# Conv, attention, mixture-of-experts and pooling layers with split-precision matrix products

A Trainium2 kernel in Tile, and a series of changes to it. Each change is traced through the code, then its result is given.

`Stream` brings weight units from DRAM in the order of use: `nc.sync` loads them into `rawp` tiles, `h` rounds each into a high part on the scalar engine, and `l` subtracts that on the vector engine to give a low part. `cur` hands the two parts of the unit at `pos` to the matmuls, `adv` drops them, and `native` units such as the band are used raw. `mm3` adds three products of high and low parts in a PSUM bank, and the residual stays in `self.x`. Large activations share the six slots of tag `b8`, and `overflow` serves experts with more than 128 tokens in a conditional block that depends on a count read at run time. The framework derives the semaphores from the tiles' accesses and gives a slot to its next tile once the earlier tile's last reader is done.

## The inputs

The reference program's inputs, by name, type and shape:

~~~text
x: float32 [1, 256, 1024]
mix_norm: float32 [2, 1024]
ffn_norm: float32 [2, 1024]
conv_w_in: float32 [1, 1024, 2048]
conv_b_in: float32 [1, 2048]
conv_w_dw: float32 [1, 31, 1024]
conv_b_dw: float32 [1, 1024]
conv_ln_g: float32 [1, 1024]
conv_ln_b: float32 [1, 1024]
conv_w_out: float32 [1, 1024, 1024]
conv_b_out: float32 [1, 1024]
kv_norm: float32 [1024]
w_kvf: float32 [1024, 2064]
b_f: float32 [16]
w_q: float32 [1, 1024, 1024]
w_o: float32 [1, 1024, 1024]
ffn_w_gate: float32 [1, 1024, 2816]
ffn_w_up: float32 [1, 1024, 2816]
ffn_w_down: float32 [1, 2816, 1024]
router_w: float32 [1, 1024, 8]
router_b: float32 [1, 8]
moe_w_gate: float32 [1, 8, 1024, 2816]
moe_w_up: float32 [1, 8, 1024, 2816]
moe_w_down: float32 [1, 8, 2816, 1024]
final_norm: float32 [1024]
pool_w_2: float32 [1, 4, 256, 256]
pool_b_2: float32 [1, 4, 256]
pool_scale_2: float32 [1, 1024]
attn_w_qkv_2: float32 [1, 1024, 1536]
attn_b_qkv_2: float32 [1, 1536]
attn_sinks_2: float32 [1, 16]
attn_w_o_2: float32 [1, 1024, 1024]
norm_mix_2: float32 [2, 1024]
norm_ffn_2: float32 [2, 1024]
ffn_w_in_2: float32 [2, 1024, 5632]
ffn_conv_w_2: float32 [2, 3, 5632]
ffn_conv_b_2: float32 [2, 5632]
ffn_w_out_2: float32 [2, 2816, 1024]
norm_f_2: float32 [1024]
~~~

## The kernel

This version passes the check below. Parts that the changes do not touch are left out, as marked.

~~~python
import numpy as np
import concourse.bass as bass
import concourse.tile as tile
from concourse import mybir
F32 = mybir.dt.float32
F32R = mybir.dt.float32r
I32 = mybir.dt.int32
AF = mybir.ActivationFunctionType
ALU = mybir.AluOpType
AX = mybir.AxisListType
PSUM = bass.MemoryType.PSUM
P = 128
S = 256
D = 1024
NT = D // P
FF = 2816
NP_FF = FF // 256
EPS = 1e-6
NEG = -1.0e30
NE = 8
EXP_UNITS = 33
TAPS = 31
HEAD_SCALE = 0.125
PE_TAPS = (0, 0, 7, 15)
ACT_TAPS = (9, 14, 11, 9)
AHEAD = ((9, 14), (10, 11), (3, 4))
RAW_BUFS = 6
HIGH_BUFS = 4
LOW_BUFS = 3
VECS = ["gm0", "gf0", "gkv", "gm1", "gf1", "gfin", "hm0", "hf0", "hm1", "hf1", "hfin"]
CONST_A = [(n, 8) for n in VECS] + [
    ("cbin", 16), ("cwdw", 8 * TAPS), ("cbdw", 8), ("lng", 8), ("lnb", 8), ("cbo", 8),
    ("ident", 128), ("one", 128)]
CONST_B = [("pb", 8), ("psc", 8), ("bq", 8), ("bk", 2), ("sink", 16),
# ... lines 35 to 37 left out
CONST_C = [("bv", 256), ("dist", 384)]
def offsets(layout):
    off, n = {}, 0
    for name, w in layout:
        off[name] = (n, w)
        n += w
    return off, n
OFF_A, NA = offsets(CONST_A)
OFF_B, NB = offsets(CONST_B)
OFF_C, NC = offsets(CONST_C)
QPERM = [h for i in range(4) for h in (i, 4 + i)] + [h for i in range(4) for h in (8 + i, 12 + i)]
# ... lines 49 to 52 left out
def unit_plan():
# ... lines 54 to 57 left out
    for p in range(4):
        u.append(("conv", "row", "conv_w_out", 256 * p))
    def ffn(ph, gate, up, g0, u0, down):
        for p in range(NP_FF):
            u.append((ph, "col", gate, g0 + 256 * p))
# ... lines 63 to 99 left out
PLAN = unit_plan()
def moe_unit(e, c, part):
    return e * EXP_UNITS + 6 * c + part
# ... lines 103 to 113 left out
BAND = -1
def consumption(phases):
    order = []
    base = {}
    for i, (ph, *_r) in enumerate(PLAN):
        base.setdefault(ph, i)
    for ph in ("conv", "ffn", "att", "moe", "pool", "ffa", "at2", "ffb"):
        if ph not in phases:
            continue
        idx = [i for i, r in enumerate(PLAN) if r[0] == ph]
        if ph == "moe":
            order += [base["moe"] + k for k in moe_order()]
        elif ph == "pool":
            order += [BAND] + idx
        else:
            order += idx
    return order, base
# ... lines 131 to 175 left out
BANDS = (0, 258, 518, 782, 1054)
# ... lines 177 to 184 left out
def shape_constants():
# ... lines 186 to 196 left out
    out["lt8"] = np.tile((e[None, :] < e[:, None]).reshape(1, 64), (P, 2))
    return {k: np.ascontiguousarray(v, dtype=np.float32) for k, v in out.items()}
def pack_consts(I):
    def vec(v):
        return np.asarray(v).reshape(-1, P).T
    def rep(v):
        v = np.asarray(v).reshape(1, -1)
        return np.broadcast_to(v, (P, v.shape[1]))
# ... lines 205 to 231 left out
def pack(I):
    I = {k: np.asarray(v) for k, v in I.items()}
    ca, cb, cc = pack_consts(I)
    x = np.ascontiguousarray(I["x"][0].reshape(S, NT, P).transpose(2, 1, 0))
    return {"xt": x, "band": band_constants(), "ca": ca, "cb": cb, "cc": cc, "ws": pack_weights(I)}
class Stream:
    def __init__(self, nc, pools, ws, band, order, native):
        self.nc, self.ws, self.band, self.order, self.native = nc, ws, band, order, native
        self.rawp, self.hp, self.lp = pools
        self.raw, self.hi, self.lo = {}, {}, {}
        self.nload = self.nh = self.nl = self.pos = 0
        self.beyond, self.spare, self.lent = set(), [], False
        self.rooms, self.over = {}, 0
    def load(self, room=None):
        i = self.nload
        if i >= len(self.order):
            return
        t = room
        if t is None:
            t = self.rawp.tile([P, 2048], F32, name="raw")
        else:
            self.beyond.add(i)
        if self.order[i] < 0:
            self.nc.sync.dma_start(out=t[:, 0:BANDS[4]], in_=self.band)
        else:
            self.nc.sync.dma_start(out=t, in_=self.ws[self.order[i]])
        self.raw[i] = t
        self.nload += 1
    def load_halves(self, between):
        for i in range(2):
            self.raw[i] = self.rawp.tile([P, 2048], F32, name="raw")
        for m in range(2):
            for i in range(2):
                w = slice(1024 * m, 1024 * m + 1024)
                self.nc.sync.dma_start(out=self.raw[i][:, w], in_=self.ws[self.order[i], :, w])
                if m == 0 and i == 0:
                    between()
        self.nload = 2
    def fill(self):
        while self.nload < len(self.order):
            if len(self.raw.keys() - self.beyond) < RAW_BUFS:
                self.load()
            elif self.spare:
                self.load(self.spare.pop(0))
            else:
                break
    def lend(self, tiles):
        self.spare, self.lent = list(tiles), True
        self.fill()
    def back(self):
        self.spare, self.lent = [], False
    def h(self, most=9):
        while most and self.nh < min(len(self.order), self.pos + HIGH_BUFS + self.over):
            i = self.nh
            if i not in self.native:
                if i not in self.raw:
                    break
                most -= 1
                own = self.rooms.get(i)
                self.hi[i] = own() if own else self.hp.tile([P, 2048], F32R, name="wh")
                self.nc.scalar.activation(out=self.hi[i], in_=self.raw[i], func=AF.Copy)
            self.nh += 1
    def l(self, most=9):
        while most and self.nl < min(self.nh, self.pos + LOW_BUFS + self.over):
            i = self.nl
            if i not in self.native:
                most -= 1
                raw = self.raw.pop(i)
                own = self.rooms.get(i)
                t = self.lo[i] = own() if own else self.lp.tile([P, 2048], F32R, name="wl")
                self.nc.vector.tensor_tensor(out=t, in0=raw, in1=self.hi[i].bitcast(F32), op=ALU.subtract)
                if self.lent and i in self.beyond:
                    self.spare.append(raw)
            self.nl += 1
        self.fill()
    def cur(self, ahead=0):
        i = self.pos + ahead
        return (self.raw[i], None) if i in self.native else (self.hi[i], self.lo[i])
    def adv(self):
        i = self.pos
        if i in self.native:
            self.raw.pop(i)
        else:
            self.hi.pop(i)
            self.lo.pop(i)
        self.pos += 1
        self.fill()
    def done(self):
        self.adv()
        self.h()
        self.l()
ALL = ("conv", "ffn", "att", "moe", "pool", "ffa", "at2", "ffb")
def emit(tc, A, phases=ALL):
    from contextlib import ExitStack
    with ExitStack() as ctx:
        Builder(tc, A, phases, ctx).run()
class Builder:
    def __init__(self, tc, A, phases, ctx):
# ... lines 330 to 332 left out
        self.cp = ep(tc.tile_pool(name="consts", bufs=1))
        self.rawp = ep(tc.tile_pool(name="rawp", bufs=RAW_BUFS))
        self.hp = ep(tc.tile_pool(name="hp", bufs=HIGH_BUFS))
        self.lp = ep(tc.tile_pool(name="lp", bufs=LOW_BUFS))
        self.b8 = ep(tc.tile_pool(name="b8", bufs=6))
        self.wk = ep(tc.tile_pool(name="wk", bufs=2))
        self.sm = ep(tc.tile_pool(name="sm", bufs=3))
        self.dram = ep(tc.tile_pool(name="dram", bufs=1, space=bass.MemoryType.DRAM))
        self.ps = ep(tc.tile_pool(name="ps", bufs=4, space=PSUM))
        ep(tc.manual_schedule())
        self.x = self.cp.tile([P, NT, S], F32, name="x")
        self.ca = self.cp.tile([P, NA], F32, name="ca")
        self.cb = self.cp.tile([P, NB], F32, name="cb")
        nv = 8 * len(VECS)
        nc.sync.dma_start(out=self.ca[:, 0:nv], in_=A["ca"][:, 0:nv])
        for b in range(2):
            nc.sync.dma_start(out=self.x[:, 4 * b:4 * b + 4, :], in_=A["xt"][:, 4 * b:4 * b + 4, :])
        order, self.base = consumption(phases)
        native = {i for i, o in enumerate(order) if o == BAND or PLAN[o][2] == "conv_w_in"}
        self.st = Stream(nc, (self.rawp, self.hp, self.lp), A["ws"], A["band"], order, native)
        for i, o in enumerate(order):
            if o != BAND and PLAN[o][1] == "pool":
                self.st.rooms[i] = lambda: self.big(F32R, "pw")
        self.st.load_halves(lambda: nc.sync.dma_start(out=self.ca[:, nv:NA], in_=A["ca"][:, nv:NA]))
        self.st.fill()
        nc.sync.dma_start(out=self.cb, in_=A["cb"])
        self.ident = self.c("ident")
        self.one = self.c("one")
        self.identr = self.cp.tile([P, P], F32R, name="identr")
        self.cmaskr = self.cp.tile([P, P], F32R, name="cmaskr")
        self.dummy = self.cp.tile([P, 1], F32, name="dummy")
        nc.gpsimd.memset(self.dummy, 0.0)
        self.loaded = False
    def table(self, func):
        self.nc.scalar.activation(out=self.dummy, in_=self.dummy, func=func)
    def c(self, name, i=0, n=None):
        if name in OFF_A:
            t, (o, w) = self.ca, OFF_A[name]
        elif name in OFF_C:
            t, (o, w) = self.cc, OFF_C[name]
        else:
            t, (o, w) = self.cb, OFF_B[name]
        if n is None:
            return t[:, o:o + w]
        return t[:, o + i:o + i + n]
    def big(self, dt, name):
        return self.b8.tile([P, 2048], dt, name=name, tag="b8")
    def bank(self, tag, dt=F32):
        return self.ps.tile([P, 512], dt, name="ps_" + tag, tag=tag)
    def mm(self, out, lhsT, rhs, start, stop):
        self.nc.tensor.matmul(out, lhsT, rhs, start=start, stop=stop, skip_group_check=True)
    def mm3(self, out, lh, ll, rh, rl, start, stop):
        self.mm(out, lh, rh, start, False)
        self.mm(out, lh, rl, False, False)
        self.mm(out, ll, rh, False, stop)
    def unit_B(self, tag, xs, fresh=False):
        H, L = self.st.cur()
        ps = self.bank(tag)
        steps = [(m, k) for k in range(NT) for m in range(2)] if fresh else [(m, k) for m in range(2) for k in range(NT)]
        for m, k in steps:
            o = ps[:, m * S:(m + 1) * S]
            w = slice(k * 256 + m * P, k * 256 + m * P + P)
            a = slice(k * S, (k + 1) * S)
            self.mm3(o, H[:, w], L[:, w], xs[0][:, a], xs[1][:, a], k == 0 and not (fresh and m), k == NT - 1)
        return ps
    def acc_new(self):
        return [self.bank("acc") for _ in range(4)]
    def unit_down(self, acc, acts, first, last, tiles=range(NT)):
        units = [self.st.cur(i) for i in range(len(acts))]
        for j in tiles:
            o = acc[j // 2][:, (j % 2) * S:(j % 2 + 1) * S]
            for i, (xh, xl) in enumerate(acts):
                H, L = units[i]
                for m in range(2):
                    w = slice(m * 1024 + j * P, m * 1024 + j * P + P)
                    a = slice(m * S, (m + 1) * S)
                    self.mm3(o, H[:, w], L[:, w], xh[:, a], xl[:, a],
                             first and i == 0 and m == 0 and j % 2 == 0, last and i == len(acts) - 1 and m == 1)
    def unit_down_rows(self, acc, acts, last, ts=range(2)):
        units = [self.st.cur(i) for i in range(len(acts))]
        for t in ts:
            for q in range(2):
                for i, (xh, xl) in enumerate(acts):
                    H, L = units[i]
# ... lines 417 to 421 left out
    def rows_of_x(self, acc):
        for j in range(NT):
            for t in range(2):
                self.mm(acc[2 * t + j // 4][:, (j % 4) * P:(j % 4) * P + P], self.x[:, j, t * P:t * P + P],
                        self.ident, j % 4 == 0, False)
    def parts(self):
        t = self.wk.tile([P, 1024], F32R, name="parts", tag="y4", bufs=3)
        return t[:, 0:512], t[:, 512:1024]
    def split(self, src, h, l):
        self.nc.scalar.activation(out=h, in_=src, func=AF.Copy)
        self.nc.vector.tensor_tensor(out=l, in0=src, in1=h.bitcast(F32), op=ALU.subtract)
    def rows(self, t, b):
        return t[:, b * 512:(b + 1) * 512]
    def x2(self, b):
        return self.x[:, 2 * b:2 * b + 2, :].rearrange("p a s -> p (a s)")
    def sum_mm(self, ps, col, sq, b, first, last):
        for jj in range(2):
            for t in range(2):
                self.mm(ps[:, col + 2 * t:col + 2 * t + 2],
                        sq[:, jj * S + t * P:jj * S + t * P + P], self.one[:, 0:2],
                        first and b == 0 and jj == 0 and t == 0, last and b == 3 and jj == 1 and t == 1)
    def sums(self, total):
        ps = self.bank("g")
        for t in range(2):
            self.mm(ps[:, 2 * t:2 * t + 2], total[:, t * P:t * P + P], self.one[:, 0:2], True, True)
        return ps[:, 0:4:2]
    def plus(self, t, u):
        self.nc.vector.tensor_tensor(out=t, in0=t, in1=u, op=ALU.add)
        return t
    def fold(self, t):
        return self.plus(t[:, 0:S], t[:, S:2 * S])
    def rstd(self, ss):
        v = self.sm.tile([P, 2], F32, name="v")
        self.nc.vector.tensor_scalar(v, ss, 1.0 / D, EPS, op0=ALU.mult, op1=ALU.add)
        return self.rsqrt(v)
    def stats(self, total):
        return self.rstd(self.sums(total))
    def rsqrt(self, v, n=2):
        nc = self.nc
        yi = self.sm.tile([P, n], I32, name="yi", tag="yi%d" % n)
        nc.vector.tensor_scalar(yi, v.bitcast(I32), 1, None, op0=ALU.logical_shift_right)
        y = self.sm.tile([P, n], F32, name="y0", tag="y0%d" % n)
        nc.vector.tensor_scalar(y.bitcast(I32), yi, -1, 0x5F3759DF, op0=ALU.mult, op1=ALU.add)
        for _ in range(3):
            y = self.newton(v, y, n)
        return y
    def rsqrt_act(self, v, n=2):
        nc = self.nc
        w = self.sm.tile([P, n], F32, name="rv", tag="yi%d" % n)
        nc.vector.reciprocal(out=w, in_=v)
        y = self.sm.tile([P, n], F32, name="y0", tag="y0%d" % n)
        nc.scalar.activation(out=y, in_=w, func=AF.Sqrt)
        return self.newton(v, y, n)
    def newton(self, v, y, n):
        nc = self.nc
        a = self.sm.tile([P, n], F32, name="na", tag="na%d" % n)
        nc.vector.tensor_tensor(out=a, in0=y, in1=y, op=ALU.mult)
        b = self.sm.tile([P, n], F32, name="nb", tag="nb%d" % n)
        nc.vector.scalar_tensor_tensor(b, a, -0.5, v, op0=ALU.mult, op1=ALU.mult)
        y2 = self.sm.tile([P, n], F32, name="ny", tag="ny%d" % n)
        nc.vector.scalar_tensor_tensor(y2, b, 1.5, y, op0=ALU.add, op1=ALU.mult)
        return y2
    def bcast(self, r, name="rb", tag="g"):
        return self.bcast_out(self.bcast_mm(r, tag), name)
    def bcast_mm(self, r, tag):
        ps = self.bank(tag)
        for t in range(2):
            self.mm(ps[:, t * P:(t + 1) * P], r[:, t:t + 1].to_broadcast([P, P]), self.ident, True, True)
        return ps
    def bcast_out(self, ps, name="rb"):
        rb = self.wk.tile([P, S], F32, name=name, tag="rb")
        self.nc.scalar.activation(out=rb, in_=ps[:, :S], func=AF.Copy)
        return rb
    def rb2(self, rb):
        return rb[:, None, :].to_broadcast([P, 2, S])
    def v2(self, t):
        return t.rearrange("p (a s) -> p a s", a=2)
    def square(self, b):
        sq = self.wk.tile([P, 512], F32, name="sq", tag="w1", bufs=4)
        self.nc.scalar.activation(out=sq, in_=self.x2(b), func=AF.Square)
        return sq
    def gained_h(self, b, gain, xs):
        for j in (2 * b, 2 * b + 1):
            self.nc.scalar.activation(out=xs[0][:, j * S:(j + 1) * S], in_=self.x[:, j, :], func=AF.Copy,
                                      scale=self.c(gain, j, 1))
    def gained_l(self, b, gain, xs):
        for j in (2 * b, 2 * b + 1):
            w = slice(j * S, (j + 1) * S)
            self.nc.vector.scalar_tensor_tensor(xs[1][:, w], self.x[:, j, :], self.c(gain, j, 1),
                                                xs[0][:, w].bitcast(F32), op0=ALU.mult, op1=ALU.subtract)
# ... lines 512 to 541 left out
    def conv(self):
        nc, st = self.nc, self.st
        W = TAPS - 1 + S
# ... lines 545 to 557 left out
        def emit(fs, n=99):
            while fs and n:
                fs.pop(0)()
                n -= 1
        def product(ps, unit, m, x, ks=range(NT)):
            for k in ks:
                w = m * 1024 + k * P
                self.mm(ps[:, m * S:(m + 1) * S], unit[:, w:w + P], x[:, k * S:(k + 1) * S], k == 0, k == NT - 1)
# ... lines 566 to 569 left out
            def one(k):
                for m in range(2):
                    i = m * n + k
                    nc.scalar.activation(out=dg[:, i * P:(i + 1) * P], in_=self.ident, func=AF.Copy,
                                         scale=self.c("cwdw", (2 * p + m) * TAPS + k0 + k, 1))
# ... lines 575 to 586 left out
        def out(p, m):
            return cc[:, (2 * p + m) * S:(2 * p + m + 1) * S]
        def glu(p, gps, aps, up, m):
            w = slice(m * S, (m + 1) * S)
            t = self.wk.tile([P, S], F32, name="gs")
            g, a = gps[:, w], aps[:, w]
            if p == 0:
                nc.vector.tensor_tensor(out=t, in0=g, in1=rb, op=ALU.mult)
                a = self.wk.tile([P, S], F32, name="us")
# ... lines 596 to 600 left out
        def tap_act(p, up, i):
            k = PE_TAPS[p] + i
            d = self.rows(cc, p) if i == 0 else self.wk.tile([P, 512], F32, name="pr", tag=("sg", "us")[i % 2])
# ... lines 604 to 622 left out
        def taps_add(p, *banks):
            for ps in banks:
                nc.vector.tensor_tensor(out=self.rows(cc, p), in0=self.rows(cc, p), in1=ps, op=ALU.add)
        def padded():
            up = self.wk.tile([P, 2 * W], F32, name="up", tag="w1", bufs=4)
            for m in range(2):
                nc.gpsimd.memset(up[:, m * W:m * W + TAPS - 1], 0.0)
            return up
        def token_sums(ps, col, tile, start, stop):
            for jj in range(2):
                for t in range(2):
                    self.mm(ps[:, col + 2 * t:col + 2 * t + 2], tile[:, jj * S + t * P:jj * S + t * P + P],
                            self.one[:, 0:2], start and jj + t == 0, stop and jj + t == 2)
        sq = {}
        def centre(b):
            nc.vector.tensor_tensor(out=self.v2(self.rows(cc, b)), in0=self.v2(self.rows(cc, b)),
                                    in1=self.rb2(mub), op=ALU.subtract)
        def squares(b):
            sq[b] = self.wk.tile([P, 512], F32, name="csq", tag="y4", bufs=3)
            nc.scalar.activation(out=sq[b], in_=self.rows(cc, b), func=AF.Square)
        def steps(p, up, done=0):
            def both(i):
                k = k0 + i
                for m, kk in ((0, k + done), (1, k)):
                    if kk < TAPS:
                        tap(p, up, m, kk)
# ... lines 649 to 704 left out
        mean = self.sm.tile([P, 2], F32, name="mu")
# ... lines 706 to 732 left out
        for col, t in ((0, self.rows(cc, 3)), (4, sq[3])):
            half = self.wk.tile([P, S], F32, name="half", tag="rb")
# ... lines 735 to 739 left out
        d = self.sm.tile([P, 2], F32, name="dmu")
        nc.vector.tensor_scalar(d, ss[:, 0:4:2], 1.0 / D, None, op0=ALU.mult)
        v = self.sm.tile([P, 2], F32, name="v")
        nc.vector.tensor_scalar(v, ss[:, 4:8:2], 1.0 / D, EPS, op0=ALU.mult, op1=ALU.add)
        d2 = self.sm.tile([P, 2], F32, name="dmu2")
# ... lines 745 to 752 left out
        def low(b):
            nc.vector.tensor_tensor(out=self.rows(sl, b), in0=self.rows(cc, b),
                                    in1=self.rows(sh, b).bitcast(F32), op=ALU.subtract)
# ... lines 756 to 780 left out
    def ffn(self, xs, total, conv=None, rows=None):
# ... lines 782 to 784 left out
        def scaled(ps, name):
            t = self.wk.tile([P, 512], F32, name=name)
# ... lines 787 to 790 left out
        def convolved(ps, tile0, name):
            W = S + 2
            up = self.wk.tile([P, 2 * W], F32, name="cu", tag="w1", bufs=4)
# ... lines 794 to 796 left out
            o = self.wk.tile([P, 512], F32, name=name)
# ... lines 798 to 810 left out
        def gate_out(p, gps):
            t = scaled(gps, "gs") if conv is None else convolved(gps, 22 + 2 * p, "gs")
            sg = self.wk.tile([P, 512], F32, name="sg")
            nc.scalar.activation(out=sg, in_=t, func=AF.Silu)
            return sg
        pend = []
        for p in range(NP_FF):
            gps = self.unit_B("g", xs, p == 0)
            st.adv()
            if p:
                sg = gate_out(p, gps)
                ups = self.unit_B("g", xs)
            else:
                r = self.stats(total)
                st.l()
                ups = self.unit_B("g", xs)
                rb = self.bcast(r)
                sg = gate_out(p, gps)
            st.adv()
            u = scaled(ups, "us") if conv is None else convolved(ups, 2 * p, "us")
            nc.vector.tensor_tensor(out=u, in0=u, in1=sg, op=ALU.mult)
            ah, al = self.parts()
            nc.scalar.activation(out=ah, in_=u, func=AF.Copy)
            if len(pend) == 2:
                if acc is None:
                    acc = self.acc_new()
                    if rows:
# ... lines 838 to 856 left out
    def unit_A(self, ps, xs, t, k0, nk, n, first, last):
        H, L = self.st.cur()
        for k in range(nk):
            a = slice((k0 + k) * S + t * P, (k0 + k) * S + t * P + P)
            w = slice(k * n, (k + 1) * n)
            self.mm3(ps, xs[0][:, a], xs[1][:, a], H[:, w], L[:, w], first and k == 0, last and k == nk - 1)
    def scaled_rows(self, ps, dst, rb):
        self.nc.vector.tensor_tensor(out=self.v2(dst), in0=self.v2(ps), in1=self.rb2(rb), op=ALU.mult)
    def gates_f(self, xs, rb, wfh, wfl):
# ... lines 866 to 871 left out
        z = self.wk.tile([16, S], F32, name="fz", tag="w1", bufs=4)
        nc.vector.tensor_tensor(out=z, in0=ps[:16, :S], in1=rb[:16, :], op=ALU.mult)
        nc.vector.tensor_scalar(z, z, self.c("bf")[:16, :], None, op0=ALU.add)
        e = self.wk.tile([16, S], F32, name="fe", tag="w1", bufs=4)
# ... lines 876 to 880 left out
    def gates_cum_a(self, lt):
# ... lines 882 to 885 left out
        ls = self.sm.tile([P, 32], F32, name="fl", bufs=1)
        nc.vector.tensor_copy(out=ls, in_=ps[:, 0:32])
        return ls
    def gates_cum_b(self, ls):
# ... lines 890 to 897 left out
        cq = self.sm.tile([P, 32], F32, name="cq", bufs=1)
# ... lines 899 to 903 left out
        ct = self.wk.tile([16, S], F32, name="ct", tag="w1", bufs=4)
        nc.vector.tensor_copy(out=ct, in_=pt[:16, :S])
        dram = self.dram.tile([16, S], F32, name="cdram")
        nc.gpsimd.dma_start(out=dram, in_=ct)
        return cq, dram
    def gates_rows(self, dram, pair):
        t = self.wk.tile([P, 512], F32, name="ck", tag=("us", "sg")[pair % 2])
        src = dram[2 * pair:2 * pair + 2, :].rearrange("h s -> (h s)")[None, :].to_broadcast([P, 512])
        self.nc.gpsimd.dma_start(out=t, in_=src)
        return t
    def att_scores(self, q, qo, kt, ko, g, bias, top, low, sinks=None):
# ... lines 915 to 924 left out
        def maxima(i):
            m = tops[i] = self.sm.tile([P, 2], F32, name="mx", bufs=4)
# ... lines 927 to 929 left out
            def last():
                nm = m if sinks is None else top(4 * g + i, m)
                dens[i] = self.softmax_exp(ss[i], nm, None if sinks is None else sinks[:, 4 * g + i:4 * g + i + 1])
            yield last
        def quotients(i):
# ... lines 935 to 937 left out
            rd = self.sm.tile([P, 2], F32, name="rd", bufs=4)
# ... lines 939 to 956 left out
    def softmax_exp(self, s, nm, sink):
        nc = self.nc
        d = self.sm.tile([P, 2], F32, name="den", bufs=4)
# ... lines 960 to 964 left out
        if sink is not None:
            es = self.sm.tile([P, 2], F32, name="es", bufs=4)
# ... lines 967 to 985 left out
    def att1(self, upd):
        nc, st = self.nc, self.st
        wfh = self.sm.tile([P, 128], F32R, name="wfh", bufs=1)
        wfl = self.sm.tile([P, 128], F32R, name="wfl", bufs=1)
        self.split(self.c("wf"), wfh, wfl)
        nc.scalar.activation(out=self.identr, in_=self.ident, func=AF.Copy)
        nc.scalar.activation(out=self.cmaskr, in_=self.c("cmask"), func=AF.Copy)
        kv, total = self.residual(upd, "gkv")
        kt = self.big(F32, "kt")
        v = self.big(F32, "v")
        v3 = v.rearrange("p (t n) -> p t n", t=2)
        mx = (self.big(F32R, "mxh"), self.big(F32R, "mxl"))
        pss = []
        for p in range(4):
            pss.append(self.unit_B("g", kv, p == 0))
            st.adv()
            if p == 0:
                r = self.stats(total)
                st.l()
                continue
            if p == 1:
                rb = self.bcast(r)
                self.scaled_rows(pss[0], self.rows(kt, 0), rb)
            if p == 2:
                ls = self.gates_cum_a(lt)
            if p == 3:
                cq, dram = self.gates_cum_b(ls)
            self.scaled_rows(pss[p], self.rows(kt, p), rb)
            st.h()
            st.l()
            if p == 1:
                lt = self.gates_f(kv, rb, wfh, wfl)
            if p in (1, 2):
                for b in (0, 1) if p == 1 else (2, 3):
# ... lines 1020 to 1033 left out
        def q_unit(g, tag):
            ps = self.unit_B("g", mx)
            st.adv()
            q = self.wk.tile([P, 512], F32, name="gs")
# ... lines 1038 to 1040 left out
        def bias(h, ps):
            for c0 in (0, S):
                self.mm(ps[:, c0:c0 + P], self.identr, self.cmaskr, False, True)
            s = self.wk.tile([P, 384], F32, name="s", tag="w1", bufs=4)
# ... lines 1045 to 1058 left out
    def att_core(self, order, q_unit, v_unit, scores, values):
        st = self.st
        q, ss, pts, os, acc = {}, {}, {}, {}, None
        for what in order:
# ... lines 1063 to 1076 left out
            elif what[0] == "t":
                pts[g] = []
                for i in range(4):
                    if i % 2 == 0:
                        pair = self.wk.tile([P, 768], F32, name="pt", tag="y4", bufs=3)
# ... lines 1082 to 1095 left out
        return acc
    def ahead(self):
        if not self.loaded:
            self.st.lend([self.big(F32, "ahead") for _ in range(2)])
        self.loaded = True
    def router(self, upd, gather_start):
# ... lines 1102 to 1104 left out
        rw = self.sm.tile([P, 64], F32, name="rwg", bufs=1)
# ... lines 1106 to 1110 left out
        ss = self.sm.tile([P, 4], F32, name="ss", bufs=1)
        v = self.sm.tile([P, 2], F32, name="v")
        for b in range(4):
# ... lines 1114 to 1125 left out
            for t in range(2):
                sq = self.wk.tile([P, 512], F32, name="sq", tag="w1", bufs=4)
# ... lines 1128 to 1139 left out
        lg = self.sm.tile([P, 16], F32, name="lg", bufs=1)
# ... lines 1141 to 1143 left out
        def rows(q, t):
            return slice(1024 * t + 512 * q, 1024 * t + 512 * q + 512)
# ... lines 1146 to 1148 left out
        def low(q):
            for t in range(2):
                w = rows(q, t)
                nc.vector.scalar_tensor_tensor(hl[:, w], hps[t, q], r[:, t:t + 1], hh[:, w].bitcast(F32),
                                               op0=ALU.mult, op1=ALU.subtract)
        sel = self.sm.tile([P, 16], F32, name="sel", bufs=1)
        gate = self.sm.tile([P, 16], F32, name="gate", bufs=1)
        c = self.wk.tile([P, 512], F32, name="cmp", tag="gs")
        c1, c2, rank = c[:, 0:128], c[:, 128:256], c[:, 256:272]
        l3 = lg.rearrange("p (t a) -> p t a", t=2)
        def m8(c):
            return c.rearrange("p (t a b) -> p t a b", t=2, a=8)
# ... lines 1161 to 1178 left out
        pos = self.sm.tile([P, 16], F32, name="pos", bufs=1)
# ... lines 1180 to 1182 left out
        cnt = self.sm.tile([P, 9], I32, name="cnt", bufs=1)
# ... lines 1184 to 1186 left out
        def gates():
            for t in range(2):
                l = lg[:, 8 * t:8 * t + 8]
                nm = self.sm.tile([P, 1], F32, name="rm", bufs=2)
                nc.vector.tensor_reduce(out=nm, in_=l, op=ALU.max, axis=AX.X, negate=True)
                ex = self.sm.tile([P, 8], F32, name="ex", bufs=2)
                nc.scalar.activation(out=ex, in_=l, func=AF.Exp, bias=nm)
                d = self.sm.tile([P, 1], F32, name="rden", bufs=2)
                nc.vector.scalar_tensor_tensor(ex, ex, 1.0, sel[:, 8 * t:8 * t + 8], op0=ALU.mult, op1=ALU.mult,
                                               accum_out=d)
                rd = self.sm.tile([P, 1], F32, name="rrd", bufs=2)
# ... lines 1198 to 1200 left out
    def moe(self, upd):
# ... lines 1202 to 1204 left out
        def gather_start(p, sel, pos):
            m = self.wk.tile([P, 512], F32R, name="selm", tag="us")
# ... lines 1207 to 1227 left out
        def gather_step(p, b):
            ps = self.bank("acc")
            gather_mm(p, b, ps, (0, 1))
            gather_out(p, b, ps)
        def gates_pos(e):
            sg = self.wk.tile([P, S], F32, name="sgt", tag="w1", bufs=4)
# ... lines 1234 to 1238 left out
        def gates_T(sg):
# ... lines 1240 to 1242 left out
            g = self.sm.tile([P, 1], F32, name="gsl", bufs=2)
            o = self.wk.tile([P, S], F32R, name="selT", tag="rb")
# ... lines 1245 to 1247 left out
        def outputs(yps, g):
            h = self.wk.tile([P, 1024], F32R, name="yh", tag="y4", bufs=3)
            ls = []
            for q in range(2):
                w = slice(512 * q, 512 * q + 512)
                l = self.wk.tile([P, 512], F32R, name="yl", tag="w1", bufs=4)
                nc.scalar.activation(out=h[:, w], in_=yps[q], func=AF.Copy, scale=g)
                nc.vector.scalar_tensor_tensor(l, yps[q], g, h[:, w].bitcast(F32), op0=ALU.mult, op1=ALU.subtract)
                ls.append(l)
            return h, ls
        def scatter_mm(y, selT, b):
            ps = self.bank("acc")
            h, ls = y
            for jj in range(2):
                j = 2 * b + jj
                o = ps[:, jj * S:(jj + 1) * S]
                self.mm(o, h[:, j * P:(j + 1) * P], selT, True, False)
                self.mm(o, ls[j // 4][:, (j % 4) * P:(j % 4 + 1) * P], selT, False, True)
            return ps
        def scatter(y, selT):
            for b in range(4):
                self.plus(self.x2(b), scatter_mm(y, selT, b))
        def unit_rows(ps, xh, xl, e):
            for u in range(2):
                H, L = st.cur()
# ... lines 1273 to 1295 left out
        def down(ah, al, e, c, ahead=True):
            nonlocal yps
            if c == 0:
                yps = [self.bank("acc") for _ in range(2)]
            nm = 4 if c < 5 else 2
            for u in range(nm // 2):
                H, L = st.cur()
                for mm in range(2):
                    m = 2 * u + mm
                    a = slice(m * P, (m + 1) * P)
                    first = c == 0 and m == 0
                    last = c == 5 and m == nm - 1
                    for q in range(2):
                        w = slice(mm * 1024 + q * 512, mm * 1024 + q * 512 + 512)
                        self.mm3(yps[q], ah[:, a], al[:, a], H[:, w], L[:, w], first, last)
                if ahead:
                    st.done()
                else:
                    st.adv()
                    if u == 0 and c < 5:
                        st.over = 1
                        st.h(1)
                        st.l(1)
            if c == 5:
                todo.append((outputs(yps, sgT[e][1]), sgT[e][0]))
        def transposed(a, n):
            ps = self.bank("acc")
            for m in range(n // P):
                nc.tensor.transpose(ps[:, m * P:(m + 1) * P], a[:, m * P:(m + 1) * P], self.ident)
            h, l = self.parts()
            self.split(ps[:, :n], h[:, :n], l[:, :n])
            return h, l
        sgT = {}
        for i, (e, c) in enumerate(seq):
            n = 512 if c < 5 else 256
            xh, xl, _m = xg[e // 2]
            gps = self.bank("g")
            unit_rows(gps, xh, xl, e)
            g = self.wk.tile([P, 512], F32, name="gs")
            nc.scalar.activation(out=g[:, :n], in_=gps[:, :n], func=AF.Silu)
            if act is not None:
                ah, al = transposed(*act)
# ... lines 1338 to 1357 left out
            else:
                ups = gps[:, n:2 * n]
            a = self.wk.tile([P, 512], F32, name="sg")
            nc.vector.tensor_tensor(out=a[:, :n], in0=ups, in1=g[:, :n], op=ALU.mult)
            st.h()
            st.l()
            if act is not None:
                down(ah, al, *seq[i - 1], ahead=i < len(seq) - 1)
            else:
                gates()
                self.pool_begin()
                self.pos2 = self.sm.tile([P, 16], F32, name="pos2", bufs=1)
                nc.vector.tensor_scalar(self.pos2, pos, -float(P), None, op0=ALU.add)
                self.most = nc.values_load(self.cnt[0:1, 8:9], min_val=0, max_val=S)
            act = (a, n)
        ah, al = transposed(*act)
        st.h(1)
        st.l(1)
        down(ah, al, *seq[-1], ahead=False)
        self.overflow(hh, hl, sel, gate, pos)
        y, w = todo.pop()
        return self.last_scatter(lambda b: scatter_mm(y, w, b))
    def last_scatter(self, mm):
        pss = {}
        def begin(b):
            pss[b] = mm(b)
        def upd(b):
            if b not in pss:
                begin(b)
            self.plus(self.x2(b), pss[b])
        upd.begin = begin
        return upd
    def overflow(self, hh, hl, sel, gate, pos):
        nc, tc, ws = self.nc, self.tc, self.A["ws"]
        iota = self.c("iota")
        pos2 = self.pos2
        ci = self.cnt
        base = self.base["moe"]
        ow, used = [self.big(F32, "ow") for _ in range(2)], []
        def expert(e):
            m = self.wk.tile([P, S], F32R, name="selm", tag="us")
            sg = self.wk.tile([P, S], F32, name="sgt", tag="w1", bufs=4)
# ... lines 1400 to 1405 left out
            xg = self.wk.tile([P, 1024], F32, name="xg2", tag="y4", bufs=3)
# ... lines 1407 to 1423 left out
            sgT = self.wk.tile([P, S], F32, name="sgT", tag="rb")
            nc.vector.tensor_copy(out=sgT, in_=ps[:, :S])
            yps = [self.bank("acc") for _ in range(2)]
            def unit(c, part):
                w = ow[len(used) % 2]
                used.append(w)
                src = ws[bass.ds(e * EXP_UNITS + (base + 6 * c + part), 1), :, :].rearrange("o p n -> (o p) n")
                nc.sync.dma_start(out=w, in_=src)
                return w
            for c in range(6):
                n = 512 if c < 5 else 256
                res = []
                for which in range(2 if c < 5 else 1):
                    ps = self.bank("g")
                    for u in range(2):
                        w = unit(c, which * 2 + u)
                        for k in range(4):
                            kk = u * 4 + k
                            self.mm(ps, xg[:, kk * P:(kk + 1) * P], w[:, k * 512:(k + 1) * 512],
                                    kk == 0, kk == NT - 1)
                    res.append(ps)
                up = res[1] if c < 5 else res[0][:, n:2 * n]
                g = self.wk.tile([P, 512], F32, name="gs")
# ... lines 1447 to 1451 left out
                a = self.wk.tile([P, 512], F32, name="sg")
# ... lines 1453 to 1460 left out
            y = self.wk.tile([P, 1024], F32, name="y", tag="y4", bufs=3)
# ... lines 1462 to 1474 left out
    def pool_begin(self):
        nc = self.nc
        self.gg = self.sm.tile([P, 8], F32, name="gg", bufs=1)
        self.og = self.sm.tile([P, 16], F32, name="og", bufs=1)
        self.pbs = self.sm.tile([P, 8], F32, name="pbs", bufs=1)
# ... lines 1480 to 1484 left out
    def pool(self, upd0):
# ... lines 1486 to 1489 left out
        H, L = st.cur(1)
        xh, xl = self.big(F32R, "xh"), self.big(F32R, "xl")
        ss = self.bank("acc")
        zps, sqs = [], []
        def squares(b):
            for m in range(2):
                j = 2 * b + m
                for t in range(2):
                    self.mm(ss[:, 2 * t:2 * t + 2], sqs[b][:, m * S + t * P:m * S + t * P + P],
                            self.og[:, 2 * j:2 * j + 2], j + t == 0, j == NT - 1)
        def mixed(b):
            ps = self.bank("g")
            for t in range(2):
                for k in range(2):
                    a = slice((2 * b + k) * S + t * P, (2 * b + k) * S + t * P + P)
                    w = slice((2 * b + k) * 256, (2 * b + k) * 256 + 256)
                    self.mm3(ps[:, t * S:(t + 1) * S], xh[:, a], xl[:, a], H[:, w], L[:, w], k == 0, k == 1)
            zps.append(ps)
        def lows(b):
            for j in (2 * b, 2 * b + 1):
                w = slice(j * S, (j + 1) * S)
                nc.vector.scalar_tensor_tensor(xl[:, w], self.x[:, j, :], self.gg[:, j:j + 1],
                                               xh[:, w].bitcast(F32), op0=ALU.mult, op1=ALU.subtract)
        st.over = 2
        if upd0 is not None:
            for i in range(3):
                upd0.begin(i)
        for b in range(4):
            if upd0 is not None:
                upd0(b)
            for j in (2 * b, 2 * b + 1):
                nc.scalar.activation(out=xh[:, j * S:(j + 1) * S], in_=self.x[:, j, :], func=AF.Copy,
                                     scale=self.gg[:, j:j + 1])
            sqs.append(self.square(b))
            if b:
                lows(b - 1)
            squares(b)
            if b == 0 and upd0 is not None:
                upd0.begin(3)
            if b == 1:
                mixed(0)
        lows(3)
        st.h(1)
        st.l(1)
        v = self.sm.tile([P, 4], F32, name="vv")
        nc.vector.tensor_scalar(v[:, 0:2], ss[:, 0:4:2], 1.0 / D, EPS, op0=ALU.mult, op1=ALU.add)
        nc.vector.tensor_scalar(v[:, 2:4], ss[:, 1:4:2], 1.0 / D, None, op0=ALU.mult)
        nc.vector.scalar_tensor_tensor(v[:, 2:4], v[:, 0:2], EPS, v[:, 2:4], op0=ALU.mult, op1=ALU.add)
        r = self.rsqrt(v, 4)
        for b in (1, 2, 3):
            mixed(b)
        z = self.big(F32, "z")
        outs = []
        rps = self.bcast_mm(r, "acc")
        for b in range(4):
            for t in range(2):
# ... lines 1546 to 1548 left out
                else:
                    nc.scalar.activation(out=o, in_=i, func=AF.Copy, scale=r[:, 2 + t:3 + t])
            ps = self.bank("acc")
            c, n = BANDS[b], P + (2 << b)
# ... lines 1553 to 1557 left out
            if b == 1:
                rb1 = self.bcast_out(rps)
        st.over = 0
        st.adv()
        st.adv()
        mix = {}
        def mixer(b):
            mix[b] = self.wk.tile([P, 512], F32, name="mix", tag="y4", bufs=3)
            for m in range(2):
                j = 2 * b + m
                nc.scalar.activation(out=mix[b][:, m * S:(m + 1) * S], in_=outs[b][:, m * S:(m + 1) * S],
                                     func=AF.Identity, scale=self.c("psc", j, 1), bias=self.pbs[:, j:j + 1])
        def normed(b):
            for j in (2 * b, 2 * b + 1):
                nc.vector.scalar_tensor_tensor(self.x[:, j, :], self.x[:, j, :], self.c("gfin", j, 1), rb1,
                                               op0=ALU.mult, op1=ALU.mult)
        def upd(b):
            if b < 3:
                mixer(b + 1)
            self.plus(self.x2(b), mix[b])
            if b < 2:
                normed(b + 2)
# ... lines 1580 to 1583 left out
    def att2(self, upd):
        nc, st = self.nc, self.st
        self.cc = self.big(F32, "cc")
        nc.sync.dma_start(out=self.cc[:, 0:NC], in_=self.A["cc"][:, 0:NC])
        xs, total = self.residual(upd, "hm1")
        kt = self.big(F32, "kt")
        v = self.big(F32, "v")
        v3 = v[:, 0:512].rearrange("p (t n) -> p t n", t=2)
        bq8 = self.sm.tile([P, 8], F32, name="bq8", bufs=1)
        nc.vector.tensor_scalar(bq8, self.c("bq"), HEAD_SCALE, None, op0=ALU.mult)
        ps = self.unit_B("g", xs, True)
        st.adv()
        r = self.stats(total)
        st.l()
# ... lines 1598 to 1604 left out
        def v_unit():
            ps = self.bank("acc")
            for t in range(2):
                self.unit_A(ps[:, t * S:(t + 1) * S], xs, t, 0, NT, 256, True, True)
            st.adv()
            for t in range(2):
                nc.vector.scalar_tensor_tensor(v3[:, t, :], ps[:, t * S:(t + 1) * S], r[:, t:t + 1], self.c("bv"),
                                               op0=ALU.mult, op1=ALU.add)
        def q_unit(u, tag):
# ... lines 1614 to 1617 left out
            q = self.wk.tile([P, 512], F32, name="gs")
# ... lines 1619 to 1626 left out
        def bias(i, ps):
            h = QPERM[i]
            slope = 2.0 ** (-8.0 / 16 * (h + 1))
            s = self.wk.tile([P, 384], F32, name="s", tag="w1", bufs=4)
            nc.vector.scalar_tensor_tensor(s, dist, -slope, ps[:, 0:384], op0=ALU.mult, op1=ALU.add)
            return s
        def top(i, m):
            nm = self.sm.tile([P, 2], F32, name="nm", bufs=4)
            nc.vector.tensor_scalar(nm, m, sinks[:, i:i + 1], -1.0, op0=ALU.max, op1=ALU.mult)
            return nm
# ... lines 1637 to 1639 left out
    def final_begin(self):
        self.hrow = self.big(F32, "hrow")
        self.nc.gpsimd.dma_start(out=self.hrow[:, 0:D], in_=self.A["cc"][:, NC:NC + D])
    def final(self, t, acc):
        nc = self.nc
        ss = self.sm.tile([P, 2], F32, name="mu")
        if t == 0:
            self.table(AF.Sqrt)
        for q in range(2):
            sq = self.wk.tile([P, 512], F32, name="sq", tag="w1", bufs=4)
            nc.scalar.activation(out=sq, in_=acc[q], func=AF.Square, accum_out=ss[:, q:q + 1])
        v = self.sm.tile([P, 2], F32, name="v")
# ... lines 1652 to 1654 left out
        for q in range(2):
            o = self.wk.tile([P, 512], F32, name="o", tag=("us", "sg")[q])
# ... lines 1657 to 1688 left out
def kernel(**inputs):
# ... lines 1690 to 1694 left out
    A = {n: nc.dram_tensor(n, a.shape, mybir.dt.from_np(a.dtype), kind="ExternalInput").ap()
         for n, a in arrays.items()}
    A["out"] = nc.dram_tensor("out", (S, D), F32, kind="ExternalOutput").ap()
# ... lines 1698 to 1702 left out
~~~

## The check

Each version is built for the chip and then run in the instruction-level simulator with its race detector on. The run must end, and the outputs must be finite and agree with the reference within bounds. A version can fail by a data race (a PSUM bank conflict among them), a semaphore race, a deadlock, NaN or inf, wrong values, a read of memory that it has not written, or a refusal by the build. The simulator fills memory that was never written with NaN and refuses most reads of bytes that still belong to an earlier tile. Tile gives a tile its slot at its first write; tiles of one tag take their slots in the order in which the code first writes them, while other ready work may be reordered; a deadlock over slots is found when the kernel is built.

## Change 1, to the kernel above

~~~diff
--- before.py
+++ after.py
@@ -385,15 +385,18 @@
         self.mm(out, lh, rh, start, False)
         self.mm(out, lh, rl, False, False)
         self.mm(out, ll, rh, False, stop)
-    def unit_B(self, tag, xs, fresh=False):
+    def unit_B(self, tag, xs):
         H, L = self.st.cur()
         ps = self.bank(tag)
-        steps = [(m, k) for k in range(NT) for m in range(2)] if fresh else [(m, k) for m in range(2) for k in range(NT)]
-        for m, k in steps:
+        for m in range(2):
             o = ps[:, m * S:(m + 1) * S]
-            w = slice(k * 256 + m * P, k * 256 + m * P + P)
-            a = slice(k * S, (k + 1) * S)
-            self.mm3(o, H[:, w], L[:, w], xs[0][:, a], xs[1][:, a], k == 0 and not (fresh and m), k == NT - 1)
+            for k in range(NT):
+                w = slice(k * 256 + m * P, k * 256 + m * P + P)
+                a = slice(k * S, (k + 1) * S)
+                if L is None:
+                    self.mm(o, H[:, w], xs[0][:, a], k == 0, k == NT - 1)
+                else:
+                    self.mm3(o, H[:, w], L[:, w], xs[0][:, a], xs[1][:, a], k == 0, k == NT - 1)
         return ps
     def acc_new(self):
         return [self.bank("acc") for _ in range(4)]
@@ -815,7 +818,7 @@
             return sg
         pend = []
         for p in range(NP_FF):
-            gps = self.unit_B("g", xs, p == 0)
+            gps = self.unit_B("g", xs)
             st.adv()
             if p:
                 sg = gate_out(p, gps)
@@ -997,7 +1000,7 @@
         mx = (self.big(F32R, "mxh"), self.big(F32R, "mxl"))
         pss = []
         for p in range(4):
-            pss.append(self.unit_B("g", kv, p == 0))
+            pss.append(self.unit_B("g", kv))
             st.adv()
             if p == 0:
                 r = self.stats(total)
@@ -1312,10 +1315,6 @@
                     st.done()
                 else:
                     st.adv()
-                    if u == 0 and c < 5:
-                        st.over = 1
-                        st.h(1)
-                        st.l(1)
             if c == 5:
                 todo.append((outputs(yps, sgT[e][1]), sgT[e][0]))
         def transposed(a, n):
@@ -1591,7 +1590,7 @@
         v3 = v[:, 0:512].rearrange("p (t n) -> p t n", t=2)
         bq8 = self.sm.tile([P, 8], F32, name="bq8", bufs=1)
         nc.vector.tensor_scalar(bq8, self.c("bq"), HEAD_SCALE, None, op0=ALU.mult)
-        ps = self.unit_B("g", xs, True)
+        ps = self.unit_B("g", xs)
         st.adv()
         r = self.stats(total)
         st.l()
~~~

The change makes `unit_B` finish one column half before the other, adds a path for `L` equal to `None`, drops its `fresh` argument, and removes the `st.over = 1` block from `down`. Two things are to be checked: whether the first half's sums survive the second half's `start` matmul in the same bank, and whether both parts of the pool unit are written before `pool` calls `st.cur(1)`.

Each half is `ps[:, m * S:(m + 1) * S]`, 256 of the bank's 512 fp32 columns. Half 0 issues all 8 values of `k`, 24 matmuls, before half 1 issues its matmul with `start`. The Trainium skill's page "PSUM — Partial Sum Buffer" states that such a matmul clears the written bits of the whole bank and leaves the data. No matmul returns to half 0 afterwards, so its sums stay, and half 1 begins on cleared bits and overwrites. `L` is `None` only for `native` units.

Call the last expert unit N; the band is N+1 and the pool unit N+2. `down` takes two units for `c < 5` and one for `c == 5`. The `st.h()` and `st.l()` before the last but one `down` run at position N-2 and leave `nh` = N+2 and `nl` = N+1.

That `down` moves `pos` to N with `over` 0. `st.h(1)`, limit N+4, then writes the high part of N+2. `st.l(1)`, limit N+3, passes the native band and writes the low part. The last `down` advances to N+1, where `st.cur(1)` finds both.

Verdict: it passes the check.

Result: the version passed the check.

## Change 2, on top of change 1

~~~diff
--- before.py
+++ after.py
@@ -1315,6 +1315,10 @@
                     st.done()
                 else:
                     st.adv()
+                    if u == 0 and c < 5:
+                        st.over = 1
+                        st.h(1)
+                        st.l(1)
             if c == 5:
                 todo.append((outputs(yps, sgT[e][1]), sgT[e][0]))
         def transposed(a, n):
@@ -1392,7 +1396,6 @@
         pos2 = self.pos2
         ci = self.cnt
         base = self.base["moe"]
-        ow, used = [self.big(F32, "ow") for _ in range(2)], []
         def expert(e):
             m = self.wk.tile([P, S], F32R, name="selm", tag="us")
             sg = self.wk.tile([P, S], F32, name="sgt", tag="w1", bufs=4)
@@ -1424,8 +1427,7 @@
             nc.vector.tensor_copy(out=sgT, in_=ps[:, :S])
             yps = [self.bank("acc") for _ in range(2)]
             def unit(c, part):
-                w = ow[len(used) % 2]
-                used.append(w)
+                w = self.big(F32, "ow")
                 src = ws[bass.ds(e * EXP_UNITS + (base + 6 * c + part), 1), :, :].rearrange("o p n -> (o p) n")
                 nc.sync.dma_start(out=w, in_=src)
                 return w
~~~

The change restores the early `st.h(1)` and `st.l(1)` in `down`, and gives each weight load in `overflow` its own `ow` tile instead of alternating between two. Two things are to be checked: whether every `ow` tile can get a `b8` slot while `hh`, `hl` and both `pw` tiles are live, and whether the `pw` tiles written in `down` find free `b8` slots.

`unit` now calls `self.big(F32, "ow")` for every load, so the 33 weight units of one expert are 33 tiles of tag `b8`, where the version it starts from used two. Their loads on `nc.sync` need nothing that the body computes, only a slot. `overflow` is a conditional block, scheduled as one unit: no outside instruction can run inside it to release a slot, so the slots that its body takes for its own tiles must be free at its start.

Call the last expert unit N and the pool unit N+2. In `down`, at `pos` N-1 with `over` 1, `h(1)` has the limit N+4 and `l(1)` N+3. Both reach N+2 and write two `pw` tiles through `rooms`. These get slots beside `hh` and `hl`: the last `unit_rows`, which reads the gathered inputs, stands before this `down`.

At the block, `hh`, `hl` and two `pw` hold four of six slots, and the body uses more than the two left. `overflow` itself takes `hh` and `hl`. The `pw` tiles are read by `mixed` in `pool`, behind the block: it also reads `xh` and `xl`, which come after the `ow` tiles in `b8`. The block waits for their slots, and they wait for the block: a deadlock.

Verdict: it deadlocks.

Result: the version deadlocked.

~~~text
DeadlockException: Deadlock detected!
Tile ow_10656 (needed by I-10571, BassTileConditionalBlock from kernel.py::1471) is waiting for a slot of tag 'b8' of pool 'b8' (bufs=6); only 4 of that tag's slots are held (by hh_4476, hl_4477, pw_10522, pw_10524), but this control-flow block can't start until as many are free as its body uses.
If the tiles on a line above must be live at the same time, raise bufs= for their tag or give some of them another tag.
  line 1699, in kernel: with _tile.TileContext(nc) as tc:
~~~

## Change 3, on top of change 1

~~~diff
--- before.py
+++ after.py
@@ -1315,6 +1315,10 @@
                     st.done()
                 else:
                     st.adv()
+                    if u == 0 and c < 5:
+                        st.over = 1
+                        st.h(1)
+                        st.l(1)
             if c == 5:
                 todo.append((outputs(yps, sgT[e][1]), sgT[e][0]))
         def transposed(a, n):
@@ -1424,8 +1428,7 @@
             nc.vector.tensor_copy(out=sgT, in_=ps[:, :S])
             yps = [self.bank("acc") for _ in range(2)]
             def unit(c, part):
-                w = ow[len(used) % 2]
-                used.append(w)
+                w = self.big(F32, "ow")
                 src = ws[bass.ds(e * EXP_UNITS + (base + 6 * c + part), 1), :, :].rearrange("o p n -> (o p) n")
                 nc.sync.dma_start(out=w, in_=src)
                 return w
@@ -1561,7 +1564,7 @@
         st.adv()
         mix = {}
         def mixer(b):
-            mix[b] = self.wk.tile([P, 512], F32, name="mix", tag="y4", bufs=3)
+            mix[b] = self.wk.tile([P, 512], F32, name="mix", tag="w1", bufs=4)
             for m in range(2):
                 j = 2 * b + m
                 nc.scalar.activation(out=mix[b][:, m * S:(m + 1) * S], in_=outs[b][:, m * S:(m + 1) * S],
~~~

The change restores the early conversions in `down`, allocates an `ow` tile per weight load in `overflow`, and moves `mix` from tag `y4` to tag `w1`. Two things are to be checked: whether each `ow` tile can get a `b8` slot beside the live `hh`, `hl` and `pw` tiles, and whether four `w1` slots suffice for `mix` together with the other `w1` tiles written while it is live.

The two tiles of `ow, used = [self.big(F32, "ow") for _ in range(2)], []` are no longer written, so they take no slot. Every call of `unit` makes its own `ow` tile in `b8`, 33 for one expert, and its load on `nc.sync` depends on nothing but a slot. The body therefore uses more than two slots. In front of it, the restored lines in `down` run `h(1)` and `l(1)` with `over` 1 and put the pool unit's high and low parts into two `pw` tiles. With `hh` and `hl` that makes four of six slots held, two free.

The `mix` tiles come later: `upd(b)` writes `mix[b + 1]` before it reads `mix[b]`, so two are live at a time. All these writes lie behind `overflow`, so the `w1` count is not what is met first.

`overflow` is a conditional block and cannot be interleaved with outside work. It waits for more than two free `b8` slots. It uses `hh` and `hl` itself, and the `pw` slots are freed only after `mixed` in `pool`, which is behind the block, since it also reads `xh` and `xl`, written in `b8` after the `ow` tiles. Neither side can move, so the build deadlocks.

Verdict: it deadlocks.

Result: the version deadlocked.

~~~text
DeadlockException: Deadlock detected!
Tile ow_10658 (needed by I-10573, BassTileConditionalBlock from kernel.py::1472) is waiting for a slot of tag 'b8' of pool 'b8' (bufs=6); only 4 of that tag's slots are held (by hh_4476, hl_4477, pw_10522, pw_10524), but this control-flow block can't start until as many are free as its body uses.
If the tiles on a line above must be live at the same time, raise bufs= for their tag or give some of them another tag.
  line 1700, in kernel: with _tile.TileContext(nc) as tc:
~~~

## Change 4, to the kernel above

~~~diff
--- before.py
+++ after.py
@@ -287,12 +287,11 @@
                 if i not in self.raw:
                     break
                 most -= 1
-                own = self.rooms.get(i)
-                self.hi[i] = own() if own else self.hp.tile([P, 2048], F32R, name="wh")
+                self.hi[i] = self.hp.tile([P, 2048], F32R, name="wh")
                 self.nc.scalar.activation(out=self.hi[i], in_=self.raw[i], func=AF.Copy)
             self.nh += 1
     def l(self, most=9):
-        while most and self.nl < min(self.nh, self.pos + LOW_BUFS + self.over):
+        while most and self.nl < min(self.nh, self.pos + LOW_BUFS):
             i = self.nl
             if i not in self.native:
                 most -= 1
~~~

The change makes `h` allocate every high part from `hp`, still honouring `over`, and makes `l` ignore `over` while still using `rooms`. Two things are to be checked: whether the high parts made under a raised `over` fit in the `HIGH_BUFS` slots of `hp` without a deadlock, and whether `l` writes the pool unit's low part before `pool` calls `st.cur(1)`.

Call the last expert unit N, the native band N+1, the pool unit N+2. At position N-2 the calls before the last but one `down` leave `nh` = N+2 and `nl` = N+1. With `pos` N-1 and `over` 1, `h(1)` writes N+2, so `hp` holds N-1, N and N+2. With `pos` N, `st.h(1)` writes N+3 beside N and N+2. In `pool`, `over = 2` raises the limit to N+7, but `h(1)` converts one unit only, N+4, beside N+2 and N+3. Three of the four slots are live each time, because the band takes none, and the reused slots were last read by matmuls issued earlier.

`l(1)` in `down` has the limit N+2 at `pos` N-1. It steps over the band and stops, writing nothing. After the second `adv`, `st.l(1)` has the limit N+3 with `nl` = N+2, finds the high part present, and writes the low part as a `pw` tile. The last `down` then moves `pos` to N+1, where `st.cur(1)` returns both parts. Beside `hh`, `hl` and two `ow`, that single `pw` is the fifth of six `b8` slots.

Verdict: it passes the check.

Result: the version passed the check.

## Change 5, to the kernel above

~~~diff
--- before.py
+++ after.py
@@ -297,8 +297,7 @@
             if i not in self.native:
                 most -= 1
                 raw = self.raw.pop(i)
-                own = self.rooms.get(i)
-                t = self.lo[i] = own() if own else self.lp.tile([P, 2048], F32R, name="wl")
+                t = self.lo[i] = self.lp.tile([P, 2048], F32R, name="wl")
                 self.nc.vector.tensor_tensor(out=t, in0=raw, in1=self.hi[i].bitcast(F32), op=ALU.subtract)
                 if self.lent and i in self.beyond:
                     self.spare.append(raw)
@@ -350,9 +349,6 @@
         order, self.base = consumption(phases)
         native = {i for i, o in enumerate(order) if o == BAND or PLAN[o][2] == "conv_w_in"}
         self.st = Stream(nc, (self.rawp, self.hp, self.lp), A["ws"], A["band"], order, native)
-        for i, o in enumerate(order):
-            if o != BAND and PLAN[o][1] == "pool":
-                self.st.rooms[i] = lambda: self.big(F32R, "pw")
         self.st.load_halves(lambda: nc.sync.dma_start(out=self.ca[:, nv:NA], in_=A["ca"][:, nv:NA]))
         self.st.fill()
         nc.sync.dma_start(out=self.cb, in_=A["cb"])
~~~

The change removes the `rooms` entries, so the pool unit's high and low parts come from `hp` and `lp` instead of `b8`, while `over` still extends both limits. Two things are to be checked: whether the high parts live under a raised `over` never need more than the `HIGH_BUFS` slots of `hp`, and whether the low parts live then never need more than the `LOW_BUFS` slots of `lp`.

Call the last expert unit N, the native band N+1, the pool unit N+2. `self.rooms.get(i)` in `h` now returns `None`, so all high parts come from `hp`. In `down`, at `pos` N-1 with `over` 1, `h(1)` writes N+2 while N-1 and N are live. At `pos` N, `st.h(1)` writes N+3 beside N and N+2. In `pool` the limit is N+7, but `h(1)` makes one unit, N+4, beside N+2 and N+3. That is three of four slots at each step, since the band has no tile.

The low parts follow the same calls. At `pos` N-1 the limit N+3 lets `l(1)` skip the band and write N+2, so `lp` holds N-1, N and N+2, with N-2 already used by the matmuls before `adv`. At `pos` N it writes N+3 in the slot of N-1, leaving N, N+2 and N+3. In `pool` it writes N+4 in the slot of N, leaving N+2, N+3 and N+4. Each time three slots are enough, and the slot taken was last read by matmuls issued earlier, so no write waits on `mixed`.

Verdict: it passes the check.

Result: the version passed the check.
